# A change to a kernel

A Trainium2 kernel in Tile for eight cores. Each change is traced through the code before it is run; then its result is given, and at the end why.

## The inputs

From the reference program:

~~~python
D_MODEL = 1024
BATCH = 1
SEQ = 1024
DEPTH = 1
MEM_LEN = 256
MIX_WIDTH = D_MODEL
GDN_HEADS = 4
GDN_HEAD_DIM = 128
GDN_WIDTH = GDN_HEADS * GDN_HEAD_DIM
CFM_WIDTH = MIX_WIDTH - GDN_WIDTH
GDN_SHORT_CONV = 4
CHUNK = 64
CFM_KERNEL = 31
XATTN_HEADS = 4
XATTN_HEAD_DIM = D_MODEL // XATTN_HEADS
D_FF = 2816
FFN_CONV = 3
EPS = 1e-6
IN_COLS = 4 * GDN_WIDTH + 2 * GDN_HEADS + 2 * CFM_WIDTH
kernel_name = "hybrid_gdn_conformer_xattn_convffn"
_drawn_inputs = setup_float32
def setup_float32(seed: int = 0) -> dict:
    key = jax.random.key(0)
    ks = jax.random.split(key, 24)
    f32 = jnp.float32
    def nrm(k, shape, scale):
        return jax.random.normal(k, shape, f32) * scale
    x = nrm(ks[0], (BATCH, SEQ, D_MODEL), 1.0)
    mem = nrm(ks[1], (BATCH, MEM_LEN, D_MODEL), 1.0)
    norm_g = 1.0 + nrm(ks[2], (DEPTH, 6, D_MODEL), 0.05)
    w_in = nrm(ks[3], (DEPTH, D_MODEL, IN_COLS), D_MODEL ** -0.5)
    gdn_conv_w = nrm(ks[4], (DEPTH, GDN_SHORT_CONV, 3 * GDN_WIDTH), GDN_SHORT_CONV ** -0.5)
    gdn_a_log = jnp.log(jax.random.uniform(ks[5], (DEPTH, GDN_HEADS), f32, 1.0, 16.0))
    dt = jnp.exp(jax.random.uniform(ks[6], (DEPTH, GDN_HEADS), f32,
                                    math.log(1e-3), math.log(1e-1)))
    gdn_dt_bias = dt + jnp.log(-jnp.expm1(-dt))
    gdn_norm_g = 1.0 + nrm(ks[7], (DEPTH, GDN_HEAD_DIM), 0.05)
    cfm_dw_w = nrm(ks[8], (DEPTH, CFM_KERNEL, CFM_WIDTH), CFM_KERNEL ** -0.5)
    cfm_dw_b = nrm(ks[9], (DEPTH, CFM_WIDTH), 0.02)
    cfm_ln_g = 1.0 + nrm(ks[10], (DEPTH, CFM_WIDTH), 0.05)
    cfm_ln_b = nrm(ks[11], (DEPTH, CFM_WIDTH), 0.02)
    w_out = nrm(ks[12], (DEPTH, MIX_WIDTH, D_MODEL), MIX_WIDTH ** -0.5)
    mem_norm_g = 1.0 + nrm(ks[13], (DEPTH, D_MODEL), 0.05)
    xa_w_q = nrm(ks[14], (DEPTH, D_MODEL, D_MODEL), D_MODEL ** -0.5)
    xa_w_kv = nrm(ks[15], (DEPTH, D_MODEL, 2 * D_MODEL), D_MODEL ** -0.5)
    xa_w_o = nrm(ks[16], (DEPTH, D_MODEL, D_MODEL), D_MODEL ** -0.5)
    ffn_w_up = nrm(ks[17], (DEPTH, D_MODEL, 2 * D_FF), D_MODEL ** -0.5)
    ffn_conv_w = nrm(ks[18], (DEPTH, FFN_CONV, 2 * D_FF), FFN_CONV ** -0.5)
    ffn_conv_b = nrm(ks[19], (DEPTH, 2 * D_FF), 0.02)
    ffn_w_down = nrm(ks[20], (DEPTH, D_FF, D_MODEL), D_FF ** -0.5)
    return {"x": x, "mem": mem, "norm_g": norm_g, "w_in": w_in, "gdn_conv_w": gdn_conv_w,
            "gdn_a_log": gdn_a_log, "gdn_dt_bias": gdn_dt_bias, "gdn_norm_g": gdn_norm_g,
            "cfm_dw_w": cfm_dw_w, "cfm_dw_b": cfm_dw_b, "cfm_ln_g": cfm_ln_g, "cfm_ln_b": cfm_ln_b,
            "w_out": w_out, "mem_norm_g": mem_norm_g, "xa_w_q": xa_w_q, "xa_w_kv": xa_w_kv,
            "xa_w_o": xa_w_o, "ffn_w_up": ffn_w_up, "ffn_conv_w": ffn_conv_w,
            "ffn_conv_b": ffn_conv_b, "ffn_w_down": ffn_w_down}
def setup_float32(seed=0):
    import zlib
    import numpy as np
    out = dict(_drawn_inputs(seed))
    spreads = {}
    factors = {'cfm_ln_b': 4.841, 'ffn_conv_b': 4.067}
    for name, (base, spread) in spreads.items():
        noise = np.random.default_rng([zlib.crc32(name.encode()), seed]).standard_normal(out[name].shape)
        drawn = base * np.exp(spread * noise) if base else spread * noise
        out[name] = __import__('jax').numpy.asarray(drawn.astype(out[name].dtype))
    for name, factor in factors.items():
        out[name] = (out[name] * factor).astype(out[name].dtype)
    return out
def setup_inputs():
    return {k: jnp.asarray(v).astype(jnp.bfloat16) for k, v in setup_float32(0).items()}
~~~

## The kernel

This version passes the check below. Parts that the changes do not touch are left out, as marked.

~~~python
import ml_dtypes
import numpy as np
import concourse.bass as bass
from concourse import mybir
from concourse.libnrt import PhysicalAddress, get_dma_mask_from_physical, logical_to_physical_core_id
AF = mybir.ActivationFunctionType
ALU = mybir.AluOpType
AX = mybir.AxisListType
BF = mybir.dt.bfloat16
F32 = mybir.dt.float32
G8 = [list(range(8))]
EPS = 1e-6
# ... lines 13 to 35 left out
def kernel(tc, ins, outs):
# ... lines 37 to 39 left out
    ng = ins["norm_g"][0]
    w_in = ins["w_in"][0].rearrange("(k p) c -> p k c", p=128)
    out = outs[0][0]
    pid_s = nc.sync.partition_id()
    hd_s = nc.sync.snap(pid_s % 4)
    hf_s = nc.sync.snap(pid_s // 4)
    pid_v = nc.vector.partition_id()
    hd_v = nc.vector.snap(pid_v % 4)
    hf_v = nc.vector.snap(pid_v // 4)
    prev_v = nc.vector.snap((pid_v + 7) % 8)
    V, S, P, T = nc.vector, nc.scalar, nc.gpsimd, nc.tensor
    D = nc.sync.dma_start
    DA = nc.scalar.dma_start
    import contextlib
    es = contextlib.ExitStack()
    with es:
        cst = es.enter_context(tc.sbuf_pool(name="cst", bufs=1))
        mid = es.enter_context(tc.sbuf_pool(name="mid", bufs=1))
        wp = es.enter_context(tc.sbuf_pool(name="wp", bufs=1))
        pP = es.enter_context(tc.psum_pool(name="pP", bufs=2))
        pC = es.enter_context(tc.psum_pool(name="pC", bufs=2))
        pN = es.enter_context(tc.psum_pool(name="pN", bufs=1))
        pS = es.enter_context(tc.psum_pool(name="pS", bufs=1))
        pF = es.enter_context(tc.psum_pool(name="pF", bufs=2))
        def mkps(pool, tag):
            def f(dt=F32):
                n = (512 if dt == F32 else 1024)
                return pool.tile([128, n], dt, name="ps" + tag, tag=tag)
            return f
        psP, psC, psN, psS, psF = mkps(pP, "P"), mkps(pC, "C"), mkps(pN, "N"), mkps(pS, "S"), mkps(pF, "F")
        s_send = mid.tile([128, 128], BF, name="s_send")
# ... lines 71 to 87 stand in the diff
        cbd = nc.inline_tensor(_const_bf(), name="cbd")
        cfd = nc.inline_tensor(_const_f32(), name="cfd")
        cmd = nc.inline_tensor(_const_core(), name="cmd")
# ... lines 91 to 111 stand in the diff
        w_kv = ep.tile([128, 8, 256], BF, name="w_kv")
        dt_b = ep.tile([128, 8], BF, name="dt_b")
        wa_v = w_in[:, :, 0:2048].rearrange("p k (b c) -> p k b c", b=4)
        wa_t = w_a[:].rearrange("p k (b c) -> p k b c", b=4)
        def load_wa(k0, k1, b0, b1):
            for b in range(b0, b1):
                D(out=wa_t[:, k0:k1, b, :], in_=wa_v[:, k0:k1, b, bass.ds(hd_s * 128, 128)])
        warm = cst.tile([128, 1], F32, name="warm")
        V.memset(warm[:], 1.0)
# ... lines 121 to 127 stand in the diff
        DA(out=rowsg[:], in_=ng[0].rearrange("(a p) -> a p", p=128))
        DA(out=w_ab[:], in_=w_in[:, :, 2048:2056])
        D(out=xt[1][:], in_=x[bass.ds(hf_s * 512 + 128, 128), :])
        src = ins["gdn_conv_w"][0].rearrange("t (b c) -> t b c", b=3)
        for t in range(3):
            D(out=rows2[4 * t:4 * t + 4, :], in_=src[:, t, bass.ds(hd_s * 128, 128)])
        for n in range(2, 4):
            D(out=xt[n][:], in_=x[bass.ds(hf_s * 512 + 128 * n, 128), :])
        load_wa(0, 8, 1, 2)
        D(out=dt_b[:, 0:4], in_=ins["gdn_a_log"][0:1, :].to_broadcast([128, 4]))
        D(out=dt_b[:, 4:8], in_=ins["gdn_dt_bias"][0:1, :].to_broadcast([128, 4]))
        load_wa(0, 8, 0, 1)
# ... lines 140 to 156 stand in the diff
        D(out=w_kv[:, :, 0:128], in_=wkv[:, :, bass.ds(pid_s * 128, 128)])
        D(out=w_kv[:, :, 128:256], in_=wkv[:, :, bass.ds(pid_s * 128 + 1024, 128)])
        xres = mid.tile([128, 1024], BF, name="xres", tag="xres")
        g1b = mid.tile([128, 1024], BF, name="g1b")
        g3b = mid.tile([128, 1024], BF, name="g3b")
        g5b = mid.tile([128, 1024], BF, name="g5b")
        fcw = ins["ffn_conv_w"][0].rearrange("t (b p) -> (t b) p", p=128)
        wo_v = ins["w_out"][0].rearrange("(k p) c -> p k c", p=128)
        wq_v = ins["xa_w_q"][0].rearrange("(k p) c -> p k c", p=128)
        wxo_v = ins["xa_w_o"][0].rearrange("(k p) c -> p k c", p=128)
        for kk in (2, 3, 0, 1):
            D(out=w_out[:, 2 * kk:2 * kk + 2, :], in_=wo_v[:, 2 * kk:2 * kk + 2, :])
        D(out=xres[:], in_=x[bass.ds(pid_s * 128, 128), :])
        D(out=g1b[:], in_=ng[1:2, :].to_broadcast([128, 1024]))
        for kk in range(4):
            D(out=w_q[:, 2 * kk:2 * kk + 2, :], in_=wq_v[:, 2 * kk:2 * kk + 2, :])
        D(out=g3b[:], in_=ng[3:4, :].to_broadcast([128, 1024]))
        D(out=g5b[:], in_=ng[5:6, :].to_broadcast([128, 1024]))
        D(out=rows3[:], in_=fcw[0:88, :])
        D(out=rows4[0:44, :], in_=fcw[88:132, :])
        D(out=rows4[44:88, :], in_=ins["ffn_conv_b"][0].rearrange("(a p) -> a p", p=128))
        ones_b = cst.tile([128, 128], BF, name="ones_b")
        P.memset(ones_b[:], 1.0)
        ones_f = cst.tile([128, 128], F32, name="ones_f")
        P.memset(ones_f[:], 1.0)
        mhalf = cst.tile([128, 8], F32, name="mhalf")
        P.memset(mhalf[:], -0.5)
        ebase = cst.tile([128, 8], F32, name="ebase")
        P.memset(ebase[:], float(np.exp(1.0)))
        cnt = [0]
        last_pow = [None]
        def rstd(ss, n, inv, pool, parts=128, eps=EPS):
            cnt[0] += 1
            t = pool.tile([128, n], F32, name=f"rs{cnt[0]}")
            V.tensor_scalar(t[:parts], ss, inv, eps, ALU.mult, ALU.add)
            r = pool.tile([128, n], F32, name=f"rr{cnt[0]}")
            last_pow[0] = P.tensor_tensor(r[:parts], t[:parts], mhalf[:parts, 0:n], ALU.pow)
            return r
        def prstd(ss, pool, parts=128):
            cnt[0] += 1
            r = pool.tile([128, 1], F32, name=f"rp{cnt[0]}")
            V.tensor_scalar_add(r[:parts], ss, EPS)
            r2 = pool.tile([128, 1], F32, name=f"rq{cnt[0]}")
            P.tensor_tensor(r2[:parts], r[:parts], mhalf[:parts, 0:1], ALU.pow)
            return r2
        def to_cols(rows, nrow, name, pool, psn):
            p = psn(BF)
            n = nrow
            T.transpose(p[:, 0:nrow], rows[0:nrow, :], cb[0:nrow, 0:nrow])
            t = pool.tile([128, n], F32, name=name)
            V.tensor_copy(t[:], p[:, 0:nrow])
            return t
        def keep_warm(after, n):
            p = psN()
            with tc.issue_after(after.ins):
# ... lines 212 to 258 stand in the diff
        x_T(0)
        x_T(1)
        r_rows(0)
        phl = psN()
        for k in range(8):
            T.matmul(phl[:, 32 * k:32 * k + 32], xh[:, k * 128:(k + 1) * 128], drh[:], start=True, stop=True)
        V.tensor_tensor(xT[:, :, 0:32], phl[:, 0:256].rearrange("p (k t) -> p k t", k=8), g0[:, :, None].to_broadcast([128, 8, 32]), ALU.mult)
# ... lines 266 to 276 stand in the diff
            lo, w = (29, 259) if hh == 0 else (288, 256)
            p = psF()
# ... lines 279 to 291 stand in the diff
                return
            sq = ep.tile([128, 256], BF, name="sq", tag="sq", bufs=2)
            V.tensor_mul(sq[:], dst, dst)
            pn = l2ps()
            for n in range(2):
                T.matmul(pn[:, n:n + 1], sq[:, n * 128:(n + 1) * 128], ones_b[:, 0:1], start=True, stop=True)
            r = rstd(pn[:, 0:2], 2, 1.0, ep)
            dr = ep.tile([128, 2, 128], BF, name="dr", tag="dr", bufs=2)
# ... lines 300 to 305 stand in the diff
        for n in range(4):
            for k in range(8):
                T.matmul(pabv[:, n, :], xT[:, k, 32 + 128 * n:160 + 128 * n], w_ab[:, k, :], start=(k == 0), stop=(k == 7))
        zab = ep.tile([128, 4, 8], F32, name="zab")
        V.tensor_tensor(zab[:], pabv, r4[:, :, None].to_broadcast([128, 4, 8]), ALU.mult)
        zz = ep.tile([128, 2, 4], F32, name="zz")
        V.tensor_scalar(zz[:, 0], zab[:, :, bass.ds(hd_v, 1)].rearrange("p n o -> p (n o)"),
                        dt_b[:, bass.ds(hd_v + 4, 1)], None, ALU.add)
        V.tensor_copy(zz[:, 1], zab[:, :, bass.ds(hd_v + 4, 1)].rearrange("p n o -> p (n o)"))
# ... lines 315 to 333 stand in the diff
        V.scalar_tensor_tensor(lnb[:], zz[:, 1], 0.0, ll[:, 1], ALU.min, ALU.subtract)
        V.tensor_scalar(gneg[:], gneg[:], na[:, bass.ds(hd_v, 1)], -1.0, ALU.mult, ALU.mult)
        pgc = psS()
        T.matmul(pgc[:, 0:4], Uf, gneg[:], start=True, stop=True)
        T.matmul(pgc[:, 4:8], ones_f[:], gneg[:], start=True, stop=True)
        gcl = ep.tile([128, 2, 4], F32, name="gcl")
        V.tensor_copy(gcl[:], pgc[:, 0:8].rearrange("p (a n) -> p a n", a=2))
        vx = ep.tile([128, 5, 4], F32, name="vx")
        ngc = ep.tile([128, 4], F32, name="ngc")
        V.tensor_scalar_mul(ngc[:], gcl[:, 0], -1.0)
        V.tensor_add(vx[:, 0], gcl[:, 0], lnb[:])
        V.tensor_sub(vx[:, 1], gcl[:, 1], gcl[:, 0])
        V.tensor_copy(vx[:, 2], lnb[:])
        V.tensor_copy(vx[:, 3], gcl[:, 1])
        V.tensor_scalar_add(vx[:, 4], gcl[:, 0], float(np.log(128.0 ** -0.5)))
        fx = ep.tile([128, 5, 4], F32, name="fx")
        S.activation(fx[:], vx[:], AF.Exp)
        def expmat(rowv, name):
            dg = ep.tile([128, 4, 128], F32, name="dg" + name, tag="dg", bufs=1)
            diag(dg[:], rowv, 4, 128)
            pe = psS()
            pev = pe[:].rearrange("p (n t) -> p n t", n=4)
            T.matmul(pe[:], ident, cb[:, None, 128:256].to_broadcast([128, 4, 128]), start=True, stop=False)
            T.matmul(pe[:], ones_f[:], dg[:].rearrange("p n t -> p (n t)"), start=False, stop=True)
            e = ep.tile([128, 4, 128], BF, name="e" + name)
            for n in range(4):
                S.activation(e[:, n, :], pev[:, n, :], AF.Exp, bias=ngc[:, n:n + 1])
            return e
# ... lines 362 to 377 stand in the diff
        qf = ep.tile([128, 4, 128], BF, name="qf")
        AT = ep.tile([128, 4, 128], BF, name="AT")
        wu = ep.tile([128, 4, 256], BF, name="wu")
        def msk(lv):
            return cb[:, None, 256 + lv * 128:384 + lv * 128].to_broadcast([128, 2, 128])
        idb2 = cb[:, None, 0:128].to_broadcast([128, 2, 128])
# ... lines 384 to 387 left out
        def l_part(hh):
            sl = slice(2 * hh, 2 * hh + 2)
            pk = (psP, psC)[hh]()
# ... lines 391 to 393 left out
            V.tensor_tensor(LT[:], v2(pk), e1[:, sl, :], ALU.mult)
            nm = ep.tile([128, 2, 128], BF, name="Nm", tag=f"Nm{hh}", bufs=2)
            V.tensor_tensor(nm[:], LT[:], msk(0), ALU.mult)
            V.tensor_tensor(nm[:], nm[:], idb2, ALU.add)
            for lv in range(1, 7):
                BT[hh][lv] = ep.tile([128, 2, 128], BF, name=f"BT{hh}{lv}", tag=f"BT{hh}", bufs=5)
                V.tensor_tensor(BT[hh][lv][:], LT[:], msk(lv), ALU.mult)
            pm = (psP, psC)[hh](BF)
            mm = ep.tile([128, 2, 128], BF, name="Mm", tag=f"Mm{hh}", bufs=2)
            for n in range(2):
# ... lines 404 to 424 stand in the diff
            for hh in range(2):
                px = (psP, psC)[hh]()
                for n in range(2):
                    T.matmul(px[:, n * 128:(n + 1) * 128], BT[hh][lv][:, n, :], Mm[hh][:, n, :], start=True, stop=True)
                X[hh] = ep.tile([128, 2, 128], BF, name="X", tag=f"X{hh}", bufs=2)
                S.mul(X[hh][:], v2(px), -1.0)
            for hh in range(2):
                pn = (psP, psC)[hh]()
# ... lines 433 to 438 left out
                N2 = ep.tile([128, 2, 128], BF, name="Nm", tag=f"Nm{hh}", bufs=2)
                if not last:
                    M2 = ep.tile([128, 2, 128], BF, name="Mm", tag=f"Mm{hh}", bufs=2)
                    mv = pn[:, 256:512].rearrange("p (n t) -> p n t", n=2)
                    evac(hh, M2[:], mv)
# ... lines 444 to 449 stand in the diff
            p = psN(BF)
            for n in range(4):
                T.transpose(p[:, n * 128:(n + 1) * 128], src[:, n, :], ident)
            return p[:, 0:512].rearrange("p (n t) -> p n t", n=4)
        pkt = tok(kT)
        V.tensor_tensor(KV[:, :, 0:128], pkt, fb(0), ALU.mult)
        V.tensor_tensor(kd[:], pkt, fb(1), ALU.mult)
        V.tensor_tensor(KV[:, :, 128:256], tok(vT), fb(2), ALU.mult)
        V.tensor_tensor(qf[:], tok(qT), fb(4), ALU.mult)
        for hh in range(2):
            pq = psN()
            for n in range(2):
                T.matmul(pq[:, n * 128:(n + 1) * 128], kT[:, 2 * hh + n, :], qT[:, 2 * hh + n, :], start=True, stop=True)
            V.tensor_tensor(AT[:, 2 * hh:2 * hh + 2, :], v2(pq), e2[:, 2 * hh:2 * hh + 2, :], ALU.mult)
        PT = ep.tile([128, 4, 128], BF, name="PT")
        for hh in range(2):
            pw = (psP, psC)[hh]()
# ... lines 467 to 469 left out
            S.mul(wu[:, 2 * hh:2 * hh + 2, 0:128], pwv[:, :, 0:128], -1.0)
            V.tensor_copy(wu[:, 2 * hh:2 * hh + 2, 128:256], pwv[:, :, 128:256])
            pp = psN()
            ppv = v2(pp)
            for n in range(2 * hh, 2 * hh + 2):
                T.matmul(ppv[:, n - 2 * hh, :], wu[:, n, 0:128], kd[:, n, :], start=True, stop=True)
                V.scalar_tensor_tensor(PT[:, n, :], ident, fx[:, 3, n:n + 1], ppv[:, n - 2 * hh, :], ALU.mult, ALU.add)
        SG = [None] * 5
        for n in range(4):
            pc = psS()
# ... lines 480 to 482 left out
            if n < 3:
                SG[n + 1] = ep.tile([128, 256], BF, name=f"SG{n + 1}")
                V.tensor_copy(SG[n + 1][:, 0:128], pc[:, 0:128])
                T.matmul(pc[:, 128:256], PT[:, n, :], SG[n][:, 128:256] if n > 0 else ident, start=True, stop=True)
                S.copy(SG[n + 1][:, 128:256], pc[:, 128:256])
            else:
# ... lines 489 to 494 stand in the diff
            T.matmul(pqtv[:, n, :], qf[:, n, :], ident, start=True, stop=False)
            T.matmul(pqtv[:, n, :], wu[:, n, 0:128], AT[:, n, :], start=False, stop=True)
        QT = ep.tile([128, 4, 128], BF, name="QT")
        S.copy(QT[:], pqtv)
        pqg = psP()
# ... lines 500 to 502 left out
        QG = ep.tile([128, 4, 128], BF, name="QG")
        S.copy(QG[:, 1:4, :], pqgv[:, 1:4, :])
        zg = ep.tile([128, 4, 128], BF, name="zg")
        rh4 = ep.tile([128, 4], F32, name="rh4")
        V.tensor_scalar_mul(rh4[:], r4[:], 0.5)
        for n in range(4):
            pgt = psF()
            for k in range(8):
                T.matmul(pgt[:, 0:128], xT[:, k, 32 + 128 * n:160 + 128 * n], w_a[:, k, 384:512], start=(k == 0), stop=(k == 7))
            tg = ep.tile([128, 128], BF, name="tg", tag="tg", bufs=4)
            S.activation(tg[:], pgt[:, 0:128], AF.Tanh, scale=rh4[:, n:n + 1])
            zr = ep.tile([128, 128], BF, name="zr", tag="zr", bufs=4)
            S.activation(zr[:], pgt[:, 0:128], AF.Copy, scale=r4[:, n:n + 1])
# ... lines 516 to 522 stand in the diff
            drm.append(dr)
        mT = ep.tile([128, 8, 256], BF, name="mT", tag="xt2")
        for m in range(2):
            for hv in range(2):
                p = psC()
                pv = p[:].rearrange("p (k t) -> p k t", k=4)
                for k in range(4):
                    T.matmul(pv[:, k, :], memt[m][:, (4 * hv + k) * 128:(4 * hv + k + 1) * 128], drm[m][:], start=True, stop=True)
# ... lines 531 to 557 stand in the diff
        for n in range(4):
            pon = po[n // 2][:, (n % 2) * 128:(n % 2 + 1) * 128]
            T.matmul(pon, AT[:, n, :], wu[:, n, 128:256], start=True, stop=False)
            if n > 0:
                T.matmul(pon, QT[:, n, :], SG[n][:, 0:128], start=False, stop=False)
            po_i = T.matmul(pon, (QT if n == 0 else QG)[:, n, :], s_in[:], start=False, stop=True)
        keep_warm(po_i, 5)
        sso = ep.tile([128, 4], F32, name="sso")
        og = ep.tile([128, 4, 128], BF, name="og")
        jko = ep.tile([128, 128], BF, name="jko")
        for hh in (0, 1):
# ... lines 569 to 608 stand in the diff
            p = psS(BF)
            with tc.issue_after(po_i.ins):
                T.transpose(p[:, 0:88], rw[0:88, :], cb[0:88, 0:88])
# ... lines 612 to 624 stand in the diff
        cc.wait_inc(sem_kv, inc, acquire=[kv_all[:]])
        y = [psC(), psC()]
        for j in range(2):
            for b in range(4):
                T.matmul(y[j][:], cT[:, b, :], w_out[:, 4 + b, j * 512:(j + 1) * 512], start=(b == 0), stop=False)
        por = psN(BF)
        porv = por[:, 0:512].rearrange("p (n t) -> p n t", n=4)
        orv = ep.tile([128, 4, 128], BF, name="orv")
        orv_i = V.tensor_copy(orv[:], o_recv[:, bass.ds(hf_v * 4, 4), :])
        for n in range(4):
            T.transpose(porv[:, n, :], orv[:, n, :], ident)
        oT = mid.tile([128, 4, 128], BF, name="oT")
        V.tensor_scalar_mul(oT[:], porv, gng[:, 0:1])
# ... lines 638 to 640 left out
        keep_warm(y_i, 8)
        w_o = wp.tile([128, 8, 1024], BF, name="w_o", tag="C")
        epool.__exit__(None, None, None)
        lpool = es.enter_context(tc.sbuf_pool(name="late", bufs=1, reuse_waits="tile"))
        wup_v = ins["ffn_w_up"][0].rearrange("(k p) c -> p k c", p=128)
        wdn_v = ins["ffn_w_down"][0].rearrange("(k p) c -> p k c", p=128)
# ... lines 647 to 658 left out
        mp = es.enter_context(tc.sbuf_pool(name="mp", bufs=1))
        sp_last = [None]
        dma_dep = [None]
        def DQ(out, in_):
            with tc.issue_after(sp_last[0].ins) if sp_last[0] is not None else contextlib.nullcontext():
                sp_last[0] = D(out=out, in_=in_)
            if dma_dep[0] is not None:
                tc.add_manual_dep(sp_last[0].ins, dma_dep[0].ins.name,
# ... lines 667 to 677 left out
            load_up(i)
        for i in range(2):
            load_down(i)
# ... lines 681 to 687 stand in the diff
        DQ(out=w_up_t[3][:, :, 1, :], in_=wup_v[:, :, 2816 + 768:2816 + 1024])
        load_down(2)
        load_down(3)
# ... lines 691 to 696 left out
        jk2 = mid.tile([128, 512], BF, name="jk2")
        def gain_part(yb, gb):
# ... lines 699 to 701 left out
            for j in range(2):
                t = mp.tile([128, 512], F32, name="pt", tag="pt", bufs=2)
                S.activation(jk2[:], yb[j][:], AF.Square, scale=1.0 / 32, accum_out=c0[:, j:j + 1])
                if j == 1:
                    r = rsum(c0, f"r{cnt[0]}")
                with tc.issue_after(ct_i[0].ins) if j == 1 else contextlib.nullcontext():
                    V.tensor_tensor(t[:], yb[j][:], gb[:, j * 512:(j + 1) * 512], ALU.mult)
                yg.append(t)
            return yg, r
        ct_i = [None]
        def rsum(c, name):
            t = mp.tile([128, 1], F32, name="ct" + name)
            ct_i[0] = V.tensor_scalar(t[:], c[:, 0:1], c[:, 1:2], EPS, ALU.add, ALU.add)
# ... lines 715 to 717 left out
        def resid(yb, gb, hin, gcol, hout, dstT, scaled):
            yg, r = gain_part(yb, gb)
            c1 = mp.tile([128, 2], F32, name=f"c1{cnt[0]}")
            for j in range(2):
                sl = slice(j * 512, (j + 1) * 512)
# ... lines 723 to 731 left out
            for k0, k1, psn in ((0, 4, psF), (4, 6, psF), (6, 8, psN)):
                p = psn()
                pv = p[:].rearrange("p (k t) -> p k t", k=4)
# ... lines 735 to 760 left out
        def q_proj(h):
            p = psP()
            pv = p[:, 0:256].rearrange("p (c t) -> p c t", c=2)
# ... lines 764 to 821 left out
        for i in range(2):
            pv = up_ps(i)
            up(pv, i, 2, 130)
            early.append(pv)
        inc = cc.remote_dma_broadcast_einops(hl_recv[:], hl_send[:], remote_sem=sem_hl, repeat="R p f -> S p R f")
        cc.wait_inc(sem_hl, inc, acquire=[hl_recv[:]], expected_ns=2000)
# ... lines 828 to 835 left out
        c2ctx = tc.collective(replica_groups=G8, shared_outs=[fin[:]], sems=2)
# ... lines 837 to 841 left out
        for i in range(22):
            if i < 2:
                pv = early[i]
                up(pv, i, 0, 2)
            else:
                pv = up_ps(i)
                up(pv, i, 0, 130)
            u = []
            for j in range(2):
                blk = i + 22 * j
                t0 = mp.tile([128, 128], F32, name=f"t0{j}", tag=f"t0{j}", bufs=3)
# ... lines 853 to 864 left out
        for j in range(2):
            sl = slice(j * 512, (j + 1) * 512)
            V.scalar_tensor_tensor(ob[:, sl], yg[j][:], r5[:, 0:1], h2[:, sl], ALU.mult, ALU.add)
        for arm in tc.SwitchCoreId([mybir.EngineType.Pool]):
# ... lines 869 to 871 left out
            pa = PhysicalAddress.from_phys(root, node_id=arm.node_id_4)
            for j in range(2):
                sl = slice(j * 512, (j + 1) * 512)
                c2.remote_dma(fin[:, r, sl], ob[:, sl], remote_sem=c2.sems[j], pid=pa.pnc, routing_id=pa.rid,
                              dma_engine_mask=get_dma_mask_from_physical(me, root))
            for j in range(2):
                if r == 0:
# ... lines 879 to 882 left out
                    c2.wait_inc(c2.sems[j], tot, acquire=[fin[:, :, j * 512:(j + 1) * 512]])
        for j in range(2):
            sl = slice(j * 512, (j + 1) * 512)
            D(out=out.rearrange("(r p) c -> p r c", p=128)[:, :, sl], in_=fin[:, :, sl])
        c2ctx.__exit__(None, None, None)
~~~

## The check

Each version is built for the chip and then run in the instruction-level simulator with its race detector on. The run must end, and the outputs must be finite and agree with the reference within bounds. A version can fail by a data race, a semaphore race, a deadlock, NaN or inf, wrong values, a read of memory that it has not written, or a refusal by the build. The simulator fills memory that was never written with NaN and refuses most reads of bytes that still belong to an earlier tile. Tile gives a tile its slot at its first write; tiles of one tag take their slots in the order in which the code first writes them, while other ready work may be reordered; a deadlock over slots is found when the kernel is built. The race detector takes semaphore waits and drains, with what follows from them, as order. Queue order serves between TensorE's matmuls and transposes, except in the row-tile case below; on another engine it does not order a compute instruction's write after an earlier compute instruction's read, whatever the distance. It also counts as data races, when nothing orders them, two engines on one PSUM bank and 32-partition quadrant, reads included; two matmuls from different row tiles of one tiling mode into one bank and quadrant; and two Pool instructions in which different Q7 cores both read or both write the same 16 partitions, the cores being counted from each operand's start partition. A wait on an engine's compute instruction covers its earlier compute instructions. Most reads of SBUF or PSUM bytes last written under another tensor's name are refused, padding included.

## Change 1, to the kernel above

~~~diff
--- before.py
+++ after.py
@@ -71,17 +71,18 @@
         s_recv = mid.tile([128, 8, 128], BF, name="s_recv")
         o_send = mid.tile([128, 8, 128], BF, name="o_send")
         o_recv = mid.tile([128, 8, 128], BF, name="o_recv")
+        c_recv = mid.tile([128, 8, 128], BF, name="c_recv")
         kv_send = mid.tile([128, 512], BF, name="kv_send")
         kv_all = mid.tile([128, 8, 512], BF, name="kv_all")
         hl_send = mid.tile([128, 16], BF, name="hl_send")
         hl_recv = mid.tile([128, 8, 16], BF, name="hl_recv")
         cctx = tc.collective(
             replica_groups=G8,
-            shared_outs=[s_recv[:], o_recv[:], kv_all[:], hl_recv[:]],
-            sems=4,
+            shared_outs=[s_recv[:], c_recv[:], o_recv[:], kv_all[:], hl_recv[:]],
+            sems=5,
         )
         cc = cctx.__enter__()
-        sem_s, sem_o, sem_kv, sem_hl = cc.sems
+        sem_s, sem_c, sem_o, sem_kv, sem_hl = cc.sems
         cb = cst.tile([128, 9 * 128], BF, name="cb")
         cf = cst.tile([128, 256], F32, name="cf")
         cm = cst.tile([128, 2], F32, name="cm")
@@ -91,21 +92,20 @@
         ident = cb[:, 0:128]
         identf = cf[:, 0:128]
         Uf = cf[:, 128:256]
-        dgc2 = wp.tile([128, 2, 31, 128], BF, name="dgc2", tag="C")
         w_q = wp.tile([128, 8, 1024], BF, name="w_q", tag="B")
         w_out = wp.tile([128, 8, 1024], BF, name="w_out", tag="A")
         epool = tc.sbuf_pool(name="early", bufs=1)
         ep = epool.__enter__()
-        w_cfm = ep.tile([128, 8, 1024], BF, name="w_cfm")
+        w_cfm = ep.tile([128, 8, 256], BF, name="w_cfm")
         w_a = ep.tile([128, 8, 512], BF, name="w_a")
         xt = [ep.tile([128, 1024], BF, name=f"xt{n}", tag="xt", bufs=4) for n in range(4)]
         xT = ep.tile([128, 8, 544], BF, name="xT")
         w_ab = ep.tile([128, 8, 8], BF, name="w_ab")
         xh = ep.tile([32, 1024], BF, name="xh")
-        rows1 = ep.tile([124, 128], BF, name="rows1")
+        rows1 = ep.tile([31, 128], BF, name="rows1")
         rows2 = ep.tile([12, 128], BF, name="rows2")
         rowsg = ep.tile([8, 128], BF, name="rowsg")
-        rows2b = ep.tile([37, 128], BF, name="rows2b")
+        rows2b = ep.tile([34, 128], BF, name="rows2b")
         rows3 = ep.tile([88, 128], BF, name="rows3")
         rows4 = ep.tile([88, 128], BF, name="rows4")
         memt = [ep.tile([128, 1024], BF, name=f"memt{m}", tag="xt", bufs=4) for m in range(2)]
@@ -121,7 +121,7 @@
         wz = ep.tile([128, 512], BF, name="wz")
         V.memset(wz[:], 0.0)
         DA(out=cb[:, 0:128], in_=cbd[:, 0:128])
-        S.activation(warm[:], warm[:], AF.Ln)
+        S.activation(warm[:], warm[:], AF.Tanh)
         D(out=xh[:], in_=x[bass.ds(hf_s * 480, 32), :])
         D(out=xt[0][:], in_=x[bass.ds(hf_s * 512, 128), :])
         D(out=cm[:], in_=cmd[bass.ds(pid_s, 1)].rearrange("a p f -> (a p) f"))
@@ -140,17 +140,17 @@
         load_wa(0, 8, 2, 3)
         D(out=cf[:], in_=cfd[:, :])
         D(out=cb[:, 128:], in_=cbd[:, 128:])
-        D(out=rows1[:], in_=ins["cfm_dw_w"][0].rearrange("t (b p) -> (t b) p", p=128))
-        for kk in range(4):
-            D(out=w_cfm[:, 2 * kk:2 * kk + 2, :], in_=w_in[:, 2 * kk:2 * kk + 2, 2056:3080])
+        D(out=rows1[:], in_=ins["cfm_dw_w"][0][:, bass.ds(hd_s * 128, 128)])
+        for a in (1, 0):
+            D(out=w_cfm[:, :, a * 128:(a + 1) * 128], in_=w_in[:, :, bass.ds(hd_s * 128 + (2056 + 512 * a), 128)])
         load_wa(0, 8, 3, 4)
-        D(out=rows2b[0:4, :], in_=ins["cfm_dw_b"][0].rearrange("(a p) -> a p", p=128))
-        D(out=rows2b[4:8, :], in_=ins["cfm_ln_g"][0].rearrange("(a p) -> a p", p=128))
-        D(out=rows2b[8:12, :], in_=ins["cfm_ln_b"][0].rearrange("(a p) -> a p", p=128))
-        D(out=rows2b[12:20, :], in_=ng[2].rearrange("(a p) -> a p", p=128))
-        D(out=rows2b[20:28, :], in_=ng[4].rearrange("(a p) -> a p", p=128))
-        D(out=rows2b[28:36, :], in_=ins["mem_norm_g"][0].rearrange("(a p) -> a p", p=128))
-        D(out=rows2b[36:37, :], in_=ins["gdn_norm_g"][0:1, :])
+        D(out=rows2b[0:1, :], in_=ins["cfm_dw_b"][0:1, bass.ds(hd_s * 128, 128)])
+        D(out=rows2b[1:5, :], in_=ins["cfm_ln_g"][0].rearrange("(a p) -> a p", p=128))
+        D(out=rows2b[5:9, :], in_=ins["cfm_ln_b"][0].rearrange("(a p) -> a p", p=128))
+        D(out=rows2b[9:17, :], in_=ng[2].rearrange("(a p) -> a p", p=128))
+        D(out=rows2b[17:25, :], in_=ng[4].rearrange("(a p) -> a p", p=128))
+        D(out=rows2b[25:33, :], in_=ins["mem_norm_g"][0].rearrange("(a p) -> a p", p=128))
+        D(out=rows2b[33:34, :], in_=ins["gdn_norm_g"][0:1, :])
         for m in range(2):
             D(out=memt[m][:], in_=mem[m * 128:(m + 1) * 128, :])
         wkv = ins["xa_w_kv"][0].rearrange("(k p) c -> p k c", p=128)
@@ -212,47 +212,52 @@
                 for _ in range(n):
                     T.matmul(p[:], ident, cb[:, 0:512], start=True, stop=True)
         g0 = cst.tile([128, 8], F32, name="g0")
-        junk = ep.tile([128, 1024], BF, name="junk")
+        junk = ep.tile([32, 1024], BF, name="junk")
+        junk2 = ep.tile([128, 1024], BF, name="junk2")
         ssx = ep.tile([128, 8], F32, name="ssx")
         def diag(dst, col, n, w):
             src_ = col if n is None else col[:, :, None].to_broadcast([128, n, w])
             pat = [[-1, w]] if n is None else [[0, n], [-1, w]]
             return P.affine_select(dst, src_, pattern=pat, compare_op=ALU.is_equal, fill=0.0, base=0, channel_multiplier=1)
         pz = psN()
-        for _ in range(9):
-            T.matmul(pz[:], ones_b[:], wz[:], start=True, stop=True)
+        for _ in range(3):
+            wz_i = T.matmul(pz[:], ones_b[:], wz[:], start=True, stop=True)
         p0 = psS(BF)
-        T.transpose(p0[:, 0:8], rowsg[0:8, :], cb[0:8, 0:8])
+        with tc.issue_after(wz_i.ins):
+            g0_i = T.transpose(p0[:, 0:8], rowsg[0:8, :], cb[0:8, 0:8])
         V.tensor_copy(g0[:], p0[:, 0:8])
+        with tc.issue_after(g0_i.ins):
+            for _ in range(3):
+                T.matmul(pz[:], ones_b[:], wz[:], start=True, stop=True)
         V.scalar_tensor_tensor(junk[:32], xh[:], 1.0 / 1024, xh[:], ALU.mult, ALU.mult, accum_out=ssx[:32, 7:8])
         rhl = prstd(ssx[:32, 7:8], ep, 32)
         P.tensor_tensor(rhl[:32], rhl[:32], cm[0:32, 0:1], ALU.mult)
         drh = ep.tile([32, 32], BF, name="drh")
-        P.affine_select(drh[:], rhl[:32, 0:1].to_broadcast([32, 32]), pattern=[[-1, 32]],
+        drh_i = P.affine_select(drh[:], rhl[:32, 0:1].to_broadcast([32, 32]), pattern=[[-1, 32]],
                         compare_op=ALU.is_equal, fill=0.0, base=0, channel_multiplier=1)
         r4 = ep.tile([128, 4], F32, name="r4")
         t4 = ep.tile([128, 4], F32, name="t4")
         rB = ep.tile([128, 544], BF, name="rB")
         P.memset(rB[:, 0:32], 1.0)
+        xe_i = [None] * 8
+        pool_i = [drh_i]
         def x_T(n):
-            S.activation(junk[:], xt[n][:], AF.Square, scale=1.0 / 32, accum_out=ssx[:, n:n + 1])
+            S.activation(junk2[:], xt[n][:], AF.Square, scale=1.0 / 32, accum_out=ssx[:, n:n + 1])
             for hv in range(2):
                 p = (psP, psC)[hv]()
                 pv = p[:].rearrange("p (k t) -> p k t", k=4)
                 for k in range(4):
                     T.matmul(pv[:, k, :], xt[n][:, (4 * hv + k) * 128:(4 * hv + k + 1) * 128], ident, start=True, stop=True)
-                if n < 3 or hv == 0:
-                    V.tensor_tensor(xT[:, 4 * hv:4 * hv + 4, 32 + 128 * n:160 + 128 * n], pv,
-                                    g0[:, 4 * hv:4 * hv + 4, None].to_broadcast([128, 4, 128]), ALU.mult)
-                else:
-                    for k in range(4):
-                        S.activation(xT[:, 4 * hv + k, 32 + 128 * n:160 + 128 * n], pv[:, k, :], AF.Copy, scale=g0[:, 4 * hv + k:4 * hv + k + 1])
+                xe_i[2 * n + hv] = V.tensor_tensor(xT[:, 4 * hv:4 * hv + 4, 32 + 128 * n:160 + 128 * n], pv,
+                                                   g0[:, 4 * hv:4 * hv + 4, None].to_broadcast([128, 4, 128]), ALU.mult)
         def r_rows(hh):
             sl = slice(2 * hh, 2 * hh + 2)
-            V.tensor_scalar_add(t4[:, sl], ssx[:, sl], EPS)
-            P.tensor_tensor(r4[:, sl], t4[:, sl], mhalf[:, 0:2], ALU.pow)
+            with tc.issue_after(xe_i[4 * hh + 2].ins):
+                V.tensor_scalar_add(t4[:, sl], ssx[:, sl], EPS)
             dr = ep.tile([128, 2, 128], BF, name="drx", tag="drx", bufs=2)
-            diag(dr[:], r4[:, sl], 2, 128)
+            with tc.issue_after(pool_i[0].ins):
+                P.tensor_tensor(r4[:, sl], t4[:, sl], mhalf[:, 0:2], ALU.pow)
+                pool_i[0] = diag(dr[:], r4[:, sl], 2, 128)
             p = psN()
             T.matmul(p[:, 0:256], ones_b[:], dr[:].rearrange("p b t -> p (b t)"), start=True, stop=True)
             S.copy(rB[:, 32 + 256 * hh:288 + 256 * hh], p[:, 0:256])
@@ -266,11 +271,13 @@
         pr2 = to_cols(rows2, 12, "pr2", ep, psS)
         V.tensor_scalar_mul(pr2[:], pr2[:], 0.5)
         dgq = ep.tile([128, 12, 128], BF, name="dgq")
-        diag(dgq[:, 4:8], pr2[:, 4:8], 4, 128)
+        with tc.issue_after(pool_i[0].ins):
+            pool_i[0] = diag(dgq[:, 4:8], pr2[:, 4:8], 4, 128)
         x_T(2)
         x_T(3)
         r_rows(1)
-        diag(dgq[:, 0:4], pr2[:, 0:4], 4, 128)
+        with tc.issue_after(pool_i[0].ins):
+            diag(dgq[:, 8:12], pr2[:, 8:12], 4, 128)
         zT = ep.tile([128, 3, 516], BF, name="zT")
         qkvT = ep.tile([128, 3, 4, 128], BF, name="qkvT")
         def proj(b, hh):
@@ -279,13 +286,14 @@
             for k in range(8):
                 T.matmul(p[:, 0:w], w_a[:, k, b * 128:(b + 1) * 128], xT[:, k, lo:lo + w], start=(k == 0), stop=(k == 7))
             V.tensor_tensor(zT[:, b, lo - 29:lo - 29 + w], p[:, 0:w], rB[:, lo:lo + w], ALU.mult)
-        def conv(b, hh, l2ps=None):
-            p2 = (psP, psC)[hh]()
+        tanh_i = [None]
+        def conv(b, hh, l2ps=None, after=None, ps=None):
+            p2 = (ps or (psP, psC)[hh])()
             for t in range(4):
                 T.matmul(p2[:, 0:256], dgq[:, 4 * b + t, :], zT[:, b, 256 * hh + t:256 * hh + t + 256], start=(t == 0), stop=(t == 3))
             th = ep.tile([128, 256], BF, name="thq", tag="thq", bufs=2)
-            with tc.issue_after(ln_i.ins):
-                S.activation(th[:], p2[:, 0:256], AF.Tanh)
+            with tc.issue_after(after.ins) if after is not None else contextlib.nullcontext():
+                tanh_i[0] = S.activation(th[:], p2[:, 0:256], AF.Tanh)
             dst = qkvT[:, b, 2 * hh:2 * hh + 2, :].rearrange("p n t -> p (n t)")
             V.scalar_tensor_tensor(dst, th[:], 1.0, p2[:, 0:256], ALU.add, ALU.mult)
             if l2ps is None:
@@ -300,6 +308,8 @@
             last_pow[0] = diag(dr[:], r, 2, 128)
             T.matmul(pn[:, 0:256], ones_b[:], dr[:].rearrange("p b t -> p (b t)"), start=True, stop=True)
             V.tensor_tensor(dst, dst, pn[:, 0:256], ALU.mult)
+        nz = ep.tile([128, 4], F32, name="nz")
+        V.tensor_copy(nz[:, 0:1], mhalf[:, bass.ds(hd_v + 4, 1)])
         proj(1, 0)
         pab = psS()
         pabv = pab[:, 0:32].rearrange("p (n c) -> p n c", n=4)
@@ -315,19 +325,15 @@
         sc = ep.tile([128, 2, 4], F32, name="sc")
         V.scalar_tensor_tensor(sc[:], zz[:], -1.0, zz[:], ALU.mult, ALU.min)
         ee = ep.tile([128, 2, 4], F32, name="ee")
-        P.tensor_tensor(ee[:].rearrange("p a n -> p (a n)"), ebase[:], sc[:].rearrange("p a n -> p (a n)"), ALU.pow)
+        na = ep.tile([128, 4], F32, name="na")
         ll = ep.tile([128, 2, 4], F32, name="ll")
-        ln_i = S.activation(ll[:], ee[:], AF.Ln, bias=ones_f[:, 0:1])
-        al = ep.tile([128, 4], F32, name="al")
-        V.tensor_copy(al[:], dt_b[:, 0:4])
-        na = ep.tile([128, 4], F32, name="na")
-        P.tensor_tensor(na[:], ebase[:, 0:4], al[:], ALU.pow)
+        conv(1, 0, psN)
+        with tc.issue_after(tanh_i[0].ins):
+            S.activation(ee[:], sc[:], AF.Exp)
+            S.activation(na[:], dt_b[:, 0:4], AF.Exp)
+            ln_i = S.activation(ll[:], ee[:], AF.Ln, bias=ones_f[:, 0:1])
         proj(1, 1)
-        conv(1, 0, psN)
-        proj(0, 0)
-        conv(1, 1, psN)
-        proj(0, 1)
-        diag(dgq[:, 8:12], pr2[:, 8:12], 4, 128)
+        conv(1, 1, psN, ln_i)
         gneg = ep.tile([128, 4], F32, name="gneg")
         lnb = ep.tile([128, 4], F32, name="lnb")
         V.scalar_tensor_tensor(gneg[:], zz[:, 0], 0.0, ll[:, 0], ALU.max, ALU.add)
@@ -362,16 +368,9 @@
         e1 = expmat(vx[:, 0], "1")
         def evac(i, dst, srcv):
             (S.copy if i % 2 == 0 else V.tensor_copy)(dst, srcv)
-        conv(0, 0, psS)
-        conv(0, 1, psS)
-        for hh in range(2):
-            proj(2, hh)
-            conv(2, hh)
-        dww = to_cols(rows1, 124, "dww", ep, psN)
-        dwwb = ep.tile([128, 31, 4], BF, name="dwwb")
-        V.tensor_scalar_mul(dwwb[:], dww[:].rearrange("p (t b) -> p t b", b=4), 0.5)
         l2_pow = last_pow[0]
-        e2 = expmat(vx[:, 4], "2")
+        dww = to_cols(rows1, 31, "dww", ep, psN)
+        V.tensor_scalar_mul(dww[:], dww[:], 0.5)
         qT, kT, vT = qkvT[:, 0], qkvT[:, 1], qkvT[:, 2]
         KV = ep.tile([128, 4, 256], BF, name="KV")
         kd = ep.tile([128, 4, 128], BF, name="kd")
@@ -404,21 +403,18 @@
                 T.transpose(pm[:, n * 128:(n + 1) * 128], nm[:, n, :], ident)
             S.copy(mm[:], pm[:, 0:256].rearrange("p (n t) -> p n t", n=2))
             Nm[hh], Mm[hh] = nm, mm
-        dgc = []
-        for b in range(4):
-            dgb = ep.tile([128, 31, 128], BF, name=f"dgc{b}") if b < 2 else dgc2[:, b - 2]
-            with tc.issue_after(l2_pow.ins):
-                for t0, t1 in ((0, 8), (8, 16), (16, 24), (24, 31)):
-                    P.affine_select(dgb[:, t0:t1, :], dwwb[:, t0:t1, b:b + 1].to_broadcast([128, t1 - t0, 128]),
-                                    pattern=[[0, t1 - t0], [-1, 128]], compare_op=ALU.is_equal, fill=0.0, base=0, channel_multiplier=1)
-            dgc.append(dgb)
+        dgc = ep.tile([128, 31, 128], BF, name="dgc")
+        with tc.issue_after(l2_pow.ins):
+            for t0, t1 in ((0, 8), (8, 16), (16, 24), (24, 31)):
+                P.affine_select(dgc[:, t0:t1, :], dww[:, t0:t1, None].to_broadcast([128, t1 - t0, 128]),
+                                pattern=[[0, t1 - t0], [-1, 128]], compare_op=ALU.is_equal, fill=0.0, base=0, channel_multiplier=1)
         l_part(0)
         l_part(1)
-        pr = to_cols(rows2b, 37, "pr", cst, psS)
-        dwb, lng, lnbi = pr[:, 0:4], pr[:, 4:8], pr[:, 8:12]
-        g2, g4, gm, gng = pr[:, 12:20], pr[:, 20:28], pr[:, 28:36], pr[:, 36:37]
-        V.tensor_scalar_mul(pr[:, 4:12], pr[:, 4:12], 0.5)
-        V.tensor_scalar_mul(pr[:, 36:37], pr[:, 36:37], 0.5)
+        pr = to_cols(rows2b, 34, "pr", cst, psS)
+        dwb, lng, lnbi = pr[:, 0:1], pr[:, 1:5], pr[:, 5:9]
+        g2, g4, gm, gng = pr[:, 9:17], pr[:, 17:25], pr[:, 25:33], pr[:, 33:34]
+        V.tensor_scalar_mul(pr[:, 1:9], pr[:, 1:9], 0.5)
+        V.tensor_scalar_mul(pr[:, 33:34], pr[:, 33:34], 0.5)
         for lv in range(1, 7):
             last = lv == 6
             X = [None, None]
@@ -444,6 +440,14 @@
                     Mm[hh] = M2
                 V.tensor_tensor(N2[:], Nm[hh][:], v2(pn), ALU.add)
                 Nm[hh] = N2
+        for b in (2, 0):
+            proj(b, 0)
+            proj(b, 1)
+            if b == 0:
+                diag(dgq[:, 0:4], pr2[:, 0:4], 4, 128)
+            for hh in range(2):
+                conv(b, hh, psS if b == 0 else None, None, psF)
+        e2 = expmat(vx[:, 4], "2")
         def fb(i):
             return fx[:, i, :, None].to_broadcast([128, 4, 128])
         def tok(src):
@@ -489,6 +493,51 @@
                 V.tensor_copy(s_send[:], pc[:, 0:128])
         inc = cc.remote_dma_broadcast_einops(s_recv[:], s_send[:], remote_sem=sem_s, repeat="R p f -> S p R f")
         cc.wait_inc(sem_s, inc, acquire=[s_recv[:]], expected_ns=2000)
+        cg = ep.tile([128, 544], BF, name="cg")
+        ct_ = ep.tile([128, 2, 544], BF, name="ctmp")
+        c_send = ep.tile([128, 8, 128], BF, name="c_send")
+        P.memset(c_send[:], 0.0)
+        phc = psN()
+        for a in (1, 0):
+            pcf = psF()
+            for k in range(8):
+                T.matmul(phc[:, 32 * a:32 * a + 32], w_cfm[:, k, a * 128:(a + 1) * 128], xT[:, k, 0:32], start=(k == 0), stop=(k == 7))
+            for k in range(8):
+                T.matmul(pcf[:], w_cfm[:, k, a * 128:(a + 1) * 128], xT[:, k, 32:544], start=(k == 0), stop=(k == 7))
+            V.tensor_tensor(ct_[:, a, 32:544], pcf[:], rB[:, 32:544], ALU.mult)
+        V.tensor_copy(ct_[:, :, 0:32], phc[:, 0:64].rearrange("p (a t) -> p a t", a=2))
+        S.activation(ct_[:, 1, :], ct_[:, 1, :], AF.Tanh, scale=0.5)
+        V.scalar_tensor_tensor(cg[:], ct_[:, 1, :], 1.0, ct_[:, 0, :], ALU.add, ALU.mult)
+        pcv = psF()
+        for t in range(31):
+            T.matmul(pcv[:], dgc[:, t, :], cg[:, 2 + t:514 + t], start=(t == 0), stop=(t == 30))
+        V.tensor_scalar(c_send[:, bass.ds(hf_v * 4, 4), :], pcv[:].rearrange("p (n t) -> p n t", n=4), dwb[:, 0:1], None, ALU.add)
+        inc = cc.remote_dma_broadcast_einops(c_recv[:], c_send[:], remote_sem=sem_c, rearrange="R p S f -> S p R f")
+        cc.wait_inc(sem_c, inc, acquire=[c_recv[:]], expected_ns=2000)
+        cv = ep.tile([128, 4, 128], BF, name="cv", tag="e1")
+        cv_i = V.tensor_copy(cv[:], c_recv[:, bass.ds(hf_v * 4, 4), :])
+        pmu = psF()
+        for b in range(4):
+            T.matmul(pmu[:, 0:128], ones_b[:], cv[:, b, :], start=(b == 0), stop=(b == 3))
+        xc = ep.tile([128, 4, 128], F32, name="xc", tag="dg", bufs=1)
+        V.scalar_tensor_tensor(xc[:], pmu[:, None, 0:128].to_broadcast([128, 4, 128]), -1.0 / 512, cv[:], ALU.mult, ALU.add)
+        xs = ep.tile([128, 4, 128], BF, name="xs")
+        S.activation(xs[:], xc[:], AF.Square)
+        pvr = psF()
+        for b in range(4):
+            T.matmul(pvr[:, 128:129], xs[:, b, :], ones_b[:, 0:1], start=(b == 0), stop=(b == 3))
+        rl = rstd(pvr[:, 128:129], 1, 1.0 / 512, ep)
+        dl = ep.tile([128, 128], F32, name="dl")
+        V.tensor_scalar_mul(dl[:], identf, rl[:, 0:1])
+        T.matmul(pvr[:, 0:128], ones_f[:], dl[:], start=True, stop=True)
+        cT = mid.tile([128, 4, 128], BF, name="cT")
+        vc = ep.tile([128, 4, 128], BF, name="vc")
+        tcf = ep.tile([128, 4, 128], BF, name="tcf")
+        V.tensor_tensor(xc[:], xc[:], pvr[:, None, 0:128].to_broadcast([128, 4, 128]), ALU.mult)
+        for b in range(4):
+            S.activation(tcf[:, b, :], xc[:, b, :], AF.Tanh, scale=lng[:, b:b + 1], bias=lnbi[:, b:b + 1])
+            V.tensor_scalar(vc[:, b, :], xc[:, b, :], lng[:, b:b + 1], lnbi[:, b:b + 1], ALU.mult, ALU.add)
+        V.scalar_tensor_tensor(cT[:], tcf[:], 1.0, vc[:], ALU.add, ALU.mult)
         pqt = psP()
         pqtv = pqt[:].rearrange("p (n t) -> p n t", n=4)
         for n in range(4):
@@ -516,7 +565,7 @@
             V.scalar_tensor_tensor(zg[:, n, :], tg[:], 1.0, zr[:], ALU.add, ALU.mult)
         drm = []
         for m in range(2):
-            S.activation(junk[:], memt[m][:], AF.Square, scale=1.0 / 32, accum_out=ssx[:, 4 + m:5 + m])
+            S.activation(junk2[:], memt[m][:], AF.Square, scale=1.0 / 32, accum_out=ssx[:, 4 + m:5 + m])
             r = prstd(ssx[:, 4 + m:5 + m], ep)
             dr = ep.tile([128, 128], BF, name=f"drm{m}")
             diag(dr[:], r[:, 0:1].to_broadcast([128, 128]), None, 128)
@@ -531,27 +580,6 @@
                 S.copy(mT[:, 4 * hv:4 * hv + 4, m * 128:(m + 1) * 128], pv)
         for k in range(8):
             P.tensor_scalar(w_kv[:, k, :], w_kv[:, k, :], gm[:, k:k + 1], None, ALU.mult)
-        xl = ep.tile([128, 8, 160], BF, name="xl", tag="dgq")
-        V.tensor_tensor(xl[:], xT[:, :, bass.ds(hd_v * 128, 160)], rB[:, None, bass.ds(hd_v * 128, 160)].rearrange("p o t -> p o t").to_broadcast([128, 8, 160]), ALU.mult)
-        P.memset(o_send[:], 0.0)
-        cg = ep.tile([128, 4, 160], BF, name="cg")
-        for b in range(4):
-            pa = psF()
-            for half in (1, 0):
-                col = half * 512 + b * 128
-                for k in range(8):
-                    T.matmul(pa[:, half * 160:half * 160 + 160], w_cfm[:, k, col:col + 128], xl[:, k, :], start=(k == 0), stop=(k == 7))
-            th = ep.tile([128, 160], BF, name="th", tag="th", bufs=2)
-            S.activation(th[:], pa[:, 160:320], AF.Tanh, scale=0.5)
-            ca = ep.tile([128, 160], BF, name="ca", tag="ca", bufs=2)
-            S.copy(ca[:], pa[:, 0:160])
-            V.scalar_tensor_tensor(cg[:, b, :], th[:], 1.0, ca[:], ALU.add, ALU.mult)
-        cv = ep.tile([128, 4, 128], BF, name="cv", tag="e1")
-        for b in range(4):
-            pcv = psF()
-            for t in range(31):
-                T.matmul(pcv[:, 0:128], dgc[b][:, t, :], cg[:, b, 2 + t:130 + t], start=(t == 0), stop=(t == 30))
-            S.activation(cv[:, b, :], pcv[:, 0:128], AF.Identity, bias=dwb[:, b:b + 1])
         s_in = ep.tile([128, 128], BF, name="s_in")
         s_in_i = V.tensor_scalar_mul(s_in[:], s_recv[:, bass.ds(hd_v, 1), :].rearrange("p o f -> p (o f)"), cm[:, 0:1])
         po = [psP(), psP()]
@@ -569,40 +597,10 @@
             for n in (2 * hh, 2 * hh + 1):
                 jko_i = S.activation(jko[:], po[hh][:, (n % 2) * 128:(n % 2 + 1) * 128], AF.Square, accum_out=sso[:, n:n + 1])
             og_i = V.tensor_tensor(og[:, 2 * hh:2 * hh + 2, :], v2(po[hh]), zg[:, 2 * hh:2 * hh + 2, :], ALU.mult)
-        with tc.issue_after(s_in_i.ins):
-            pmu = psF()
-            for b in range(4):
-                T.matmul(pmu[:, 0:128], ones_b[:], cv[:, b, :], start=(b == 0), stop=(b == 3))
-            xc = ep.tile([128, 4, 128], F32, name="xc", tag="dg", bufs=1)
-            V.scalar_tensor_tensor(xc[:], pmu[:, None, 0:128].to_broadcast([128, 4, 128]), -1.0 / 512, cv[:], ALU.mult, ALU.add)
-            xs = ep.tile([128, 4, 128], BF, name="xs", tag="e2")
-            with tc.issue_after(jko_i.ins):
-                S.activation(xs[:], xc[:], AF.Square)
-            pvr = psF()
-            for b in range(4):
-                pvr_i = T.matmul(pvr[:, 128:129], xs[:, b, :], ones_b[:, 0:1], start=(b == 0), stop=(b == 3))
-            with tc.issue_after(og_i.ins):
-                rl = rstd(pvr[:, 128:129], 1, 1.0 / 512, ep)
-                ln_pow = last_pow[0]
         ro = rstd(sso[:], 4, 1.0 / 128, ep)
         os_i = V.tensor_tensor(o_send[:, bass.ds(hf_v * 4, 4), :], og[:], ro[:, :, None].to_broadcast([128, 4, 128]), ALU.mult)
         inc = cc.remote_dma_broadcast_einops(o_recv[:], o_send[:], remote_sem=sem_o, rearrange="R p S f -> S p R f")
         cc.wait_inc(sem_o, inc, acquire=[o_recv[:]], expected_ns=2000)
-        with tc.issue_after(og_i.ins):
-            if True:
-                dl = ep.tile([128, 128], F32, name="dl")
-                V.tensor_scalar_mul(dl[:], identf, rl[:, 0:1])
-                T.matmul(pvr[:, 0:128], ones_f[:], dl[:], start=True, stop=True)
-                cT = mid.tile([128, 4, 128], BF, name="cT")
-                vc = ep.tile([128, 4, 128], BF, name="vc")
-                tcf = ep.tile([128, 4, 128], BF, name="tcf")
-                for b in range(4):
-                    V.tensor_tensor(xc[:, b, :], xc[:, b, :], pvr[:, 0:128], ALU.mult)
-                for b in range(4):
-                    S.activation(tcf[:, b, :], xc[:, b, :], AF.Tanh, scale=lng[:, b:b + 1], bias=lnbi[:, b:b + 1])
-                    V.tensor_scalar(vc[:, b, :], xc[:, b, :], lng[:, b:b + 1], lnbi[:, b:b + 1], ALU.mult, ALU.add)
-                for b in range(4):
-                    V.scalar_tensor_tensor(cT[:, b, :], tcf[:, b, :], 1.0, vc[:, b, :], ALU.add, ALU.mult)
         f3 = cst.tile([128, 88], F32, name="f3")
         f4 = cst.tile([128, 88], F32, name="f4")
         for t_, rw in ((f3, rows3), (f4, rows4)):
@@ -612,13 +610,12 @@
             with tc.issue_after(os_i.ins):
                 V.tensor_copy(t_[:], p[:, 0:88])
         pkk = psP()
-        with tc.issue_after(pvr_i.ins):
+        with tc.issue_after(po_i.ins):
             for k in range(8):
                 T.matmul(pkk[:, 0:256], w_kv[:, k, 0:128], mT[:, k, :], start=(k == 0), stop=(k == 7))
             for m in range(2):
                 for k in range(8):
                     kv_i = T.matmul(pkk[:, 256 + m * 128:384 + m * 128], mT[:, k, m * 128:(m + 1) * 128], w_kv[:, k, 128:256], start=(k == 0), stop=(k == 7))
-        keep_warm(kv_i, 6)
         with tc.issue_after(jko_i.ins):
             S.copy(kv_send[:], pkk[:])
         inc = cc.remote_dma_broadcast_einops(kv_all[:], kv_send[:], remote_sem=sem_kv, repeat="R p f -> S p R f")
@@ -681,7 +678,7 @@
         dma_dep[0] = s_in_i
         load_up(2)
         DQ(out=w_up_t[3][:, :, 0, :], in_=wup_v[:, :, 768:1024])
-        dma_dep[0] = ln_pow
+        dma_dep[0] = s_in_i
         for kk in range(4):
             DQ(out=w_o[:, 2 * kk:2 * kk + 2, :], in_=wxo_v[:, 2 * kk:2 * kk + 2, :])
         dma_dep[0] = orv_i
~~~

### Trace

1. Hunks in the diff's order.
- Lines 71–87: adds `c_recv` to `mid` (8·128·2 = 2048 bytes per partition), a fifth shared output and a fifth semaphore `sem_c`.
- Lines 91–111: drops `dgc2` (tag C); shrinks `w_cfm` to 256 columns, `rows1` to 31 rows, `rows2b` to 34.
- 121–156: warm function is now Tanh; loads take one channel block by `hd_s`; `rows2b` is repacked.
- 212–276: splits `junk`/`junk2`, splits the warm matmuls on `pz`, adds `issue_after` edges through `xe_i` and `pool_i`, reorders the `dgq` diagonals.
- 279–333: `conv` gains `after` and `ps`; adds `nz`; `ee` and `na` become ACT Exp; projections 0 and 2 move later.
- 362–449: one `dgc`, new `pr` columns, blocks 2 and 0 convolved after the level loop, `e2` later.
- 489–522: new conformer block on `phc`, `pcf`, `pcv`, `pmu`, `pvr`, with `c_send`, `c_recv`, `cT`; `junk2` for the memory norm.
- 531–608: removes the old conformer block, including `P.memset(o_send[:], 0.0)`, and the old norm block.
- 612–687: the `pkk` edge becomes `po_i`, one `keep_warm` goes, and `ln_pow` becomes `s_in_i`.

2. Collective setup: is the unpacking aligned? Five names come from `cc.sems` with `sems=5`, and five outputs are listed. Each `wait_inc` pairs its own semaphore with its own buffer: `sem_c` with `c_recv`, `sem_o` with `o_recv`. Aligned.

3. Row packing. `rows2b` rows are 0:1, 1:5, 5:9, 9:17, 17:25, 25:33, 33:34, which total 34. `pr` slices use the same limits. Halving `pr[:, 1:9]` covers `lng` and `lnbi`; column 33 is `gng`; `dwb` at column 0 stays unscaled. `rows1` is [31,128] from `cfm_dw_w[:, hd*128 ...]`, transposed with `cb[0:31, 0:31]`, so `dww` is [128,31], halved. Every row is loaded before it is read.

4. Early issue edges: can one form a cycle? `r_rows(0)` uses `xe_i[2]`, set by `x_T(1)` with `hv=0`; `r_rows(1)` uses `xe_i[6]`, set by `x_T(3)`. Both are set before use. `pool_i` runs `drh_i`, diag in `r_rows(0)`, diag of `dgq[4:8]`, diag in `r_rows(1)`, then `dgq[8:12]`: forward only. The `pz` matmuls wait on `g0_i`, which waits on the first three `pz` matmuls and holds a psS slot, not psN. No cycle.

5. `conv` operands. `conv(1, ·)` reads `dgq[4:8]`; `conv(2, ·)` reads `dgq[8:12]`, written after `r_rows(1)`; `diag(dgq[:, 0:4] ...)` precedes `conv(0, ·)`. All three are written. `ee` is Exp of `sc`, equal to the old power of e; `na` is Exp of `dt_b[:, 0:4]`, loaded from `gdn_a_log`. ACT reads bf16 and fp32 in SBUF, which is legal. `conv(1,1,psN,ln_i)` places its Tanh behind Ln, and Ln sits behind the first Tanh: forward. `nz` reads a column 4..7 of the eight of `mhalf`, which the memset wrote.

6. New conformer, arithmetic. For `a=1` and `a=0` the weights are columns 2568 and 2056 plus `hd*128`, gate and value. The main 512 columns are multiplied by `rB[:, 32:544]`. The halo is copied raw; is it unnormalised? `xT[:, :, 0:32]` came through `drh`, which holds the row scale and the mask, and `rB[:, 0:32]` is 1.0, so no factor is missing. Tap windows of `cg`: t=0 gives 2:514, t=15 gives 17:529, t=30 gives 32:544, inside 544 and causal.

7. New conformer, PSUM. `phc` holds two groups in one bank, columns 32:64 first and 0:32 afterwards. Each runs k=0..7 to the end before the other starts, so the clear at the second start loses no open sum; PSUM in the Trainium skill says that `first_mm` clears bits and not data. `pvr` column 128 is read into `rl` before the matmul into `pvr[:, 0:128]`, which depends on `dl` and hence on `rl`. psF has two slots; `pcf`, `pcf`, `pcv`, `pmu`, `pvr` are each drained by a V operation that needs no later psF tile. No slot cycle is visible.

8. Exchange of `c_send`. `P.memset(c_send[:], 0.0)` fills blocks 0..7. The V write then fills `hf_v*4 .. hf_v*4+3`: blocks 0..3 on cores 0–3, 4..7 on cores 4–7. The broadcast with `R p S f -> S p R f` sends block S of core R to slot R of core S. `cv` takes slots `hf_v*4 ..+4`, which come from the four cores of the same half, one per channel block. All bytes of the source are written first.

9. SBUF tags. `cv` takes tag `e1` after `l_part` has used `e1`; `xc` takes `dg` after the second `expmat`, now earlier than the conformer. `xs` has its own slot of 1 KiB. The early pool loses 12 KiB in `w_cfm` and a `dgc` buffer of 7936 bytes, against small additions. Tag C now holds `w_o` and `fin`. `mid` grows by 2 KiB; the late total cannot be formed from the printed lines.

10. Waits that went with the removed blocks. `pvr_i`, `ln_pow`, `rl` and `dl`: the printed users are rewritten to `po_i` and `s_in_i`, and `rl`, `dl` and `cT` are now made earlier, before the `y` matmuls. `xl` and the list `dgc[b]` have no remaining printed user.

11. The removed memset. Who writes `o_send` now? The deleted block held `P.memset(o_send[:], 0.0)`. No added line names `o_send`; the added memset names `c_send`. The surviving writer is `V.tensor_tensor(o_send[:, bass.ds(hf_v * 4, 4), :], og[:], ...)`. On core 0 it writes blocks 0..3; on core 3, 0..3; on core 7, 4..7. `o_send` is a [128, 8, 128] tile of `mid`, so the other four blocks, 1024 bytes per partition, have no printed writer.

12. Are those blocks read? `cc.remote_dma_broadcast_einops(o_recv[:], o_send[:], ..., rearrange="R p S f -> S p R f")` has the whole tile as its source. Core 0 sends block 4 to core 4, block 5 to core 5, up to block 7; core 7 sends blocks 0..3 to cores 0..3. So on every core half the source is memory that was never written. In the version before, the zeros covered it.

13. Does the value reach an output? `orv` copies only `o_recv[:, hf_v*4 ..+4]`, filled by cores of the same half with written blocks. So the NaN fill stops in the unused slots of `o_recv`, and the final values would be right. The fault is the DMA's own read of unwritten bytes, which the check counts as a failure. It depends on no schedule. The Trainium skill does not say how a remote DMA treats such bytes; the check's rule decides.

14. Ranking. The unwritten half of `o_send` is certain on every core, at the third exchange. The growth of `mid` is only a possible build matter and small. NaN on the way is another name for the same event, but the direct form is an uninitialised read. The forecast is a failure at the `o_send` broadcast as a read of memory never written.

Verdict before the run: it reads memory that it has not written, or goes out of bounds (chance of passing: 8 in 100).

### Result

The version read memory that it had not written, or went out of bounds.

~~~text
concourse.bass_interp.WorkerFailure: Worker process crashed during simulation: 1 (exit code 1), 2 (exit code 1), 3 (exit code 1), 4 (exit code 1), 5 (exit code 1), 6 (exit code 1), 7 (exit code 1), 8 (exit code 1)
Worker 1 raised RuntimeError: Attempt to read data for sbuf tensor o_send_124 (id: 8) accessed memory that's uninitialized
(The other workers' errors are in this exception's `raised`, and on stderr.)
~~~

## Trying a fix

Steps 11 and 12 found this fault. The message names `o_send_124` as uninitialized in worker 1: `P.memset(o_send[:], 0.0)` went out with the old conformer block, and the surviving `V.tensor_tensor` writes only four of the eight blocks that the broadcast into `o_recv` reads.

~~~diff
--- before.py
+++ after.py
@@ -498,4 +498,5 @@
         c_send = ep.tile([128, 8, 128], BF, name="c_send")
         P.memset(c_send[:], 0.0)
+        P.memset(o_send[:], 0.0)
         phc = psN()
         for a in (1, 0):
~~~

The memset gives all eight blocks of `o_send` a writer before the later `V.tensor_tensor` and the broadcast, as the version before had. It adds no tile and no space, and Tile orders the overlapping vector write after it. `c_send` already follows this pattern and its exchange stands earlier in the code. What remains is a second fault hidden behind the first, in the edges around the `y` matmuls or in the Pool order, which the crash may have kept from showing. Chance of passing: 77 in 100.

The patched version passed the check.

The run confirms that one added `P.memset(o_send[:], 0.0)` is enough for the checker; the patched version was not run on a chip. The patch gives all eight blocks a writer before the send. It only quiets the check: by the printed code, the added zeros reach only slots of `o_recv` that no core reads, so the values that are read stay the same. It gives up no part of the change: it restores one line, beside the `c_send` memset, at the cost of one Pool instruction and the order of the vector write behind it. The second fault that the forecast allowed for did not show.

## Why change 1 failed

The deciding rule is the check's: a broadcast with `rearrange=` that reads source memory never written is refused, whether or not the value reaches an output. The broadcast with `rearrange=` is a push whose source is the whole tile, so each block needs a writer. Before the change, the memset in the old conformer block protected the half that the vector write leaves out.

On a chip only the checker objects: the code has `orv` copy `o_recv[:, bass.ds(hf_v * 4, 4), :]`, slots filled by cores of the same half with blocks they wrote, so stale bytes reach only unread slots. A chip run was not run.

The trace in hindsight. The forecast was right. Steps 11 and 12 decided it, and step 13 correctly kept the fill out of the output. Step 9 left the late space total open; the patched version, which differs by one added memset and allocates nothing more, was built, so that doubt is settled. The same pass settles for the checker the psF slot doubt of step 7 and the issue edges of step 4.

To carry over. When a change deletes a block of computation, list every buffer that the block initialised for code outside it, and check that every later read of such a buffer, a whole-tile send included, still finds a writer for each byte. This check demands that even for blocks whose received copies nobody reads.
